# A change to a kernel

A Trainium2 kernel in raw Bass. Each change is traced through the code before it is run; then its result is given, and at the end why.

## The inputs

From the reference program:

~~~python
D_MODEL = 1024
BATCH = 1
SEQ = 512
DEPTH = 1
MEM_LEN = 256
CONV_W = 512
CONV_WIDTH = 3
ATT_HEADS = 8
ATT_DH = 64
ATT_W = ATT_HEADS * ATT_DH
MOBA_BLOCK = 256
MOBA_TOPK = 3
Q_CHUNK = 16
MEM_HEADS = 4
MEM_DH = 128
MEM_W = MEM_HEADS * MEM_DH
NUM_BUCKETS = 32
MAX_EXACT = NUM_BUCKETS // 2
MAX_DISTANCE = 1024
D_FF = 2816
FFN_CONV_WIDTH = 3
N_BRANCHES = 3
RMS_EPS = 1e-6
NEG = -1e30
IN_SPLITS = [CONV_W, CONV_W, CONV_W, ATT_W, ATT_W, ATT_W, MEM_W, D_MODEL, D_MODEL, D_MODEL]
IN_COLS = sum(IN_SPLITS)
IN_OFFSETS = list(np.cumsum(IN_SPLITS)[:-1])
HG_HEADS = 4
HG_DK = 128
HG_DV = 128
HG_WIDTH = HG_HEADS * HG_DV
SA_HEADS = 4
SA_DH = 64
SA_WIDTH = SA_HEADS * SA_DH
MEM_DH_2 = 64
MEM_WIDTH = MEM_HEADS * MEM_DH_2
MIX_WIDTH = HG_WIDTH + SA_WIDTH + MEM_WIDTH
IDX_HEADS = 8
IDX_DH = 64
TOPK_MAX = 256
N_MEM = 256
D_FF_2 = -(-8 * D_MODEL // (3 * 256)) * 256
CHUNK = 64
Q_BLOCK = 128
EPS = 1e-6
IN_WIDTH = sum(IN_SIZES)
f32 = jnp.float32
def setup_inputs(seed=0):
    out = dict(first_inputs(seed))
    for name, value in second_inputs(seed + 1).items():
        if name != "x":
            out[name + "_2"] = value
    return out
def setup_inputs(seed=0):
    import zlib
    import numpy as np
    out = dict(_drawn_inputs(seed))
    spreads = {}
    factors = {'g_mem': 7.573,
     'b_gate': 8.0,
     'ffn_conv_b': 5.857,
     'norm_mix_2': 6.531,
     'norm_mem_2': 41.967,
     'norm_ffn_2': 16.492,
     'hg_out_gain_2': 21.643,
     'sa_q_gain_2': 141.559,
     'sa_k_gain_2': 97.483,
     'mem_q_gain_2': 37.76,
     'mem_k_gain_2': 46.289}
    for name, (base, spread) in spreads.items():
        noise = np.random.default_rng([zlib.crc32(name.encode()), seed]).standard_normal(out[name].shape)
        drawn = base * np.exp(spread * noise) if base else spread * noise
        out[name] = __import__('jax').numpy.asarray(drawn.astype(out[name].dtype))
    for name, factor in factors.items():
        out[name] = (out[name] * factor).astype(out[name].dtype)
    return out
~~~

## The kernel

This version passes the check below. Parts that the changes do not touch are left out, as marked.

~~~python
import math
from contextlib import ExitStack
import numpy as np
import concourse.bass as bass
from concourse import mybir
F32 = mybir.dt.float32
F32R = mybir.dt.float32r
U8 = mybir.dt.uint8
ACT = mybir.ActivationFunctionType
ALU = mybir.AluOpType
AX = mybir.AxisListType
P = 128
D = 1024
KT = D // P
S = 512
TT = S // P
M = 256
MT = M // P
SLOT = 2048
COLS = SLOT // KT
DFF = 2816
FT = DFF // P
HEADS, DH = 8, 64
MHEADS, MDH = 4, 128
NB, NB_EXACT, NB_DIST = 32, 16, 1024
HG, HDK = 4, 128
SAH = 4
# ... lines 28 to 32 left out
LEVELS = 7
VEC = {}
# ... lines 35 to 52 left out
UNITS = ([("mem", h, i, M) for h in range(MHEADS) for i in range(TT)]
         + [("att", h, i, P * (i + 1)) for h in range(HEADS) for i in range(TT)]
         + [("mem_2", h, i, M) for h in range(SAH) for i in range(TT)]
         + [("sa", h, i, P * (i + 1)) for i in range(TT) for h in range(SAH)])
UNIT0 = {"mem": 0, "att": 16, "mem_2": 48, "sa": 64}
# ... lines 58 to 62 left out
NLP = 4
LAG = 3
# ... lines 65 to 70 left out
LOWS = [("mem", KT), ("x", KT), ("turn_mem", 4), ("turn_att", 4), ("conv", 4), ("merged", KT), ("ffn", KT),
        ("mem_2", KT), ("x_2", KT), ("turn_mix", KT), ("ffn_2", KT)]
# ... lines 73 to 80 left out
    def __init__(self, bank, before, ready, load, per=0, ready_per=0):
        self.bank, self.before, self.ready, self.load = bank, before, ready, load
        self.per, self.ready_per = per, ready_per
def plan_banks():
# ... lines 85 to 114 left out
    def attention(kind, n):
        for s in range(n):
            w = UNIT0[kind] + s
            use(("S", w), S_BANKS_2[s % 3] if kind == "mem_2" else S_BANKS[s % 4])
# ... lines 119 to 122 left out
    use(("spread", "mem"), 6)
# ... lines 124 to 126 left out
    attention("mem", MHEADS * TT)
# ... lines 128 to 160 left out
    tiles("self", HG, (4, 5, 6, 7))
    for lv in range(LEVELS):
        tiles(("level", lv), 2, (4 + 2 * (lv % 2), 5 + 2 * (lv % 2)))
    attention("mem_2", 2 * SAH * TT)
# ... lines 165 to 189 left out
def build(nc, A, out):
    slot = plan_banks()
    ctx = ExitStack()
    with ctx:
        base = (nc.sbuf_base + 63) // 64 * 64
        K = 1024
        def at(name, offset, shape, dt=F32):
            return nc.alloc_sbuf_tensor_at(name, [P, *shape], dt, offset=base + offset)
# ... lines 198 to 207 left out
        ssq_mem = at("ssq_mem", 102 * K, [M])
# ... lines 209 to 215 left out
        AR = small + 4352
# ... lines 217 to 219 left out
        memT = at("memT", AR + 48 * K, [KT, M])
        mn_hi = at("mn_hi", AR + 72 * K, [KT, M], F32R)
        mn_lo = at("mn_lo", AR + 80 * K, [KT, M], F32R)
# ... lines 223 to 225 left out
        mk = at("mk", AR + 56 * K, [4, M])
# ... lines 227 to 231 left out
        row = [at(f"row{s}", AR + (80 + 2 * s) * K, [S]) for s in range(NLP)]
        pT = [at(f"pT{s}", AR + (88 + 2 * s) * K, [TT, P]) for s in range(2)]
        rms_mem = at("rms_mem", AR + 92 * K, [M])
# ... lines 235 to 250 left out
        mem2T = at("mem2T", 32 * K, [KT, M])
        mn2_hi = at("mn2_hi", 40 * K, [KT, M], F32R)
        mn2_lo = at("mn2_lo", AR + 88 * K, [KT, M], F32R)
        mix = at("mix", AR, [TT, D])
        g_tok = [at("g_tok0", AR + 64 * K, [TT, COLS]), at("g_tok1", AR + 26 * K, [TT, COLS])]
        abs_z = at("abs_z", AR + 16 * K, [HG * S])
        km_tok = at("km_tok", AR + 24 * K, [MT, M])
        km_sq = at("km_sq", AR + 40 * K, [MT, M])
        kmT = [at("kmT_even", AR + 26 * K, [2, M]), at("kmT_odd", AR + 24 * K, [2, M])]
        vm = at("vm", AR + 28 * K, [MT, M])
        masks = at("masks", AR + 30 * K, [LEVELS + 1, P], U8)
        masks_in = at("masks_in", AR + 48 * K, [LEVELS + 1, P], mybir.dt.int32)
        causal = at("causal", AR + 31 * K, [P])
        iw = at("iw", AR + 31 * K + 512, [TT, IDXH])
        e_last = at("e_last", AR + 31 * K + 640, [HG, TT])
# ... lines 266 to 270 left out
        tok = [at(f"tok{c}", AR + (40 - 20 * c) * K, [TT, M]) for c in range(2)]
        tok_sq = at("tok_sq", AR + 44 * K, [TT, M])
        state = at("state", AR + 80 * K, [TT - 1, HG, HDK])
# ... lines 274 to 277 left out
        sv = at("sv", AR + 68 * K, [TT, M])
        lf = at("lf", AR + 72 * K, [HG * S])
        kk = at("kk", AR + 80 * K, [HG * S])
        qf = at("qf", AR + 88 * K, [HG * S])
        sfx = at("sfx", AR, [HG * S])
        z = [at(f"z{s}", AR + (32 - 24 * s) * K, [HG * S]) for s in range(2)]
        kT = at("kT", AR + 40 * K, [TT - 1, HG, HDK])
        hg_sq = [at(f"hg_sq{s}", AR + (20 + 2 * s) * K, [S]) for s in range(2)]
        th = [at(f"th{s}", AR + (24 + s) * K, [COLS]) for s in range(2)]
# ... lines 287 to 292 stand in the diff
        bank = [ctx.enter_context(nc.psum_tensor(f"bank{b}", [P, 512], F32)) for b in range(8)]
        def sem(name):
            return ctx.enter_context(nc.semaphore(name))
        raw_full = [sem(f"raw_full{s}") for s in range(2)]
        hi_ready = sem("hi_ready")
        lo_ready = sem("lo_ready")
# ... lines 299 to 332 left out
        log_in, log_ready, log_used = sem("log_in"), sem("log_ready"), sem("log_used")
        hq_ready = sem("hq_ready")
        rms_col = sem("rms_col")
        up_ready, low_ready, z_ready, prefix_ready = sem("up_ready"), sem("low_ready"), sem("z_ready"), sem("prefix_ready")
        suffix_ready, kk_ready = sem("suffix_ready"), sem("kk_ready")
        decayed, state_ready = sem("decayed"), sem("state_ready")
# ... lines 339 to 354 left out
        def _(sp):
# ... lines 356 to 379 left out
            def mem_half(c):
                half = slice(c * KT // 2, (c + 1) * KT // 2)
# ... lines 382 to 420 left out
        def _(pool):
# ... lines 422 to 447 left out
            pool.wait_ge(log_used, 1)
# ... lines 449 to 451 left out
        def _(act):
            link = Chain(act, act_step)
            n = {"sq": 0, "heads": 0, "x": 0}
            def ready(key, i=None):
                act.wait_ge(*completion(key, i))
# ... lines 457 to 479 left out
            def raised(hi, src, gain, j):
                nc.scalar.activation(hi, src, ACT.Copy, scale=vcol(gain, j)).then_inc(rounded, 1)
# ... lines 482 to 485 left out
            def tokens_out(name, dst, first=0, count=TT):
                for t in range(first, first + count):
                    ready((name, t))
                    frees((name, t), nc.scalar.activation(dst(t), B((name, t))[:, 0:COLS], ACT.Copy,
                                                          scale=st[:, 5, t % TT:t % TT + 1]))
            def turned(name, tiles, dst, scale=1.0):
                for j in tiles:
                    ready((name, j))
                    nc.scalar.activation(dst(j), B((name, j))[:, :], ACT.Copy, scale=scale).then_inc(rounded, 1)
            def attention(kind, count, between=None):
                rb, tb = (row, pT) if kind in ("mem", "att") else (row_2, pT_2)
                for s in range(count + LAG):
                    if s >= LAG:
                        w = UNIT0[kind] + s - LAG
                        keys = UNITS[w][3]
                        ready(("T", w))
                        if w >= 2:
                            ready(("O", w - 2))
                        frees(("T", w), nc.scalar.activation(
                            tb[w % 2][:, 0:keys // P, :], B(("T", w))[:, 0:keys].rearrange("p (c t) -> p c t", t=P),
                            ACT.Copy))
                    if s < count:
                        w = UNIT0[kind] + s
                        keys = UNITS[w][3]
                        act.wait_ge(neg_max, w + 1)
                        src = rb[w % NLP][:, 0:keys]
                        if UNITS[w][0] in ("mem", "mem_2"):
                            src = B(("S", w))[:, 0:keys]
# ... lines 514 to 519 stand in the diff
                        nc.scalar.activation(rb[w % NLP][:, 0:keys], src, ACT.Exp, bias=mx[:, w % 8, 1:2], scale=scale,
                                             accum_out=mx[:, w % 8, 2:3]).then_inc(exp_ready, 1)
                    if between is not None:
                        between(s)
            def head_squares(src, dst):
                nc.scalar.activation(dst, src, ACT.Square).then_inc(heads_sq, 1)
# ... lines 526 to 554 left out
            for j in range(KT):
# ... lines 556 to 559 left out
                if j == 5:
                    keep_rms("mem", rms_mem, M)
# ... lines 562 to 566 left out
            for m in range(2):
                for t in (2 * m, 2 * m + 1):
                    ready(("mem_v", t))
                    frees(("mem_v", t), nc.scalar.activation(mv[:, t % 2, m * COLS:(m + 1) * COLS],
                                                             B(("mem_v", t))[:, 0:COLS], ACT.Copy,
                                                             scale=st[:, 5, 8 + t % 2:9 + t % 2]))
# ... lines 573 to 586 left out
            attention("mem", MHEADS * TT, value_tiles)
# ... lines 588 to 630 left out
            def up_turn(name, i=None):
                it = 0 if i is None else i + 1
                for m in range(2):
                    if i is not None:
                        round_w(FIRST["up"] + m + 4, i, 2)
                    elif m:
                        round_w(FIRST["up"] + 3)
                    for c in (2 * m, 2 * m + 1):
# ... lines 639 to 643 left out
                        nc.scalar.activation(y[c][:, :], tap[c % 2][:, :], ACT.Identity,
                                             bias=vec[:, bass.ds(j + VEC["ffn_conv_b"], 1)],
                                             scale=vec[:, bass.ds(j + (VEC["ffn_conv_w"] + 2 * 2 * FT), 1)]
# ... lines 647 to 672 left out
            norm_root("down", S + M)
# ... lines 674 to 680 left out
            for t in range(4):
                ready(("mem_kv_2", t))
                dst = km_tok if t < 2 else vm
                frees(("mem_kv_2", t), nc.scalar.activation(dst[:, t % 2, :], B(("mem_kv_2", t))[:, 0:M], ACT.Copy,
                                                            scale=st[:, 5, 10 + t % 2:11 + t % 2]))
# ... lines 686 to 697 left out
            for t in range(TT):
                ins = nc.scalar.activation(iw[:, t, :], B(("iw", 0))[:, t * IDXH:(t + 1) * IDXH], ACT.Copy,
                                           scale=st[:, 5, 4 + t:5 + t])
            frees(("iw", 0), ins)
            round_w(FIRST["hf"])
            for odd in range(2):
                rows_ = slice(64 * odd, 64 * odd + 64)
                for f in range(2):
                    ready(("turn_km", f))
                    ins = nc.scalar.activation(kmT[odd][rows_, f, :], B(("turn_km", f))[rows_, 0:M], ACT.Copy,
                                               scale=vcol("mem_k_gain", 0)[rows_, :])
# ... lines 709 to 716 left out
            def turned_heads(name, dst, gain):
                for f in range(2):
                    ready((name, f))
                    if name == "turn_sk":
                        nc.scalar.activation(dst[0][0:64, f, :], B((name, f))[0:64, :], ACT.Copy,
                                             scale=vcol(gain, 0)[0:64, :])
                        frees((name, f), nc.scalar.activation(dst[1][64:P, f, :], B((name, f))[64:P, :], ACT.Copy,
                                                              scale=vcol(gain, 0)[64:P, :]))
                        continue
                    frees((name, f), nc.scalar.activation(dst[:, f, :], B((name, f))[:, :], ACT.Copy,
                                                              scale=vcol(gain, 0)))
            round_w(FIRST["hf"] + 1)
            for m in range(2):
                round_w(FIRST["hf"] + m + 2)
                for t in (2 * m, 2 * m + 1):
                    wait_own(("hf", t))
                    nc.scalar.activation(abs_z[:, t * S:(t + 1) * S], lf[:, t * S:(t + 1) * S], ACT.Abs
                                         ).then_inc(log_in, 1)
            act.wait_ge(log_in, 4)
            link(nc.scalar.activation(abs_z[:, :], abs_z[:, :], ACT.Exp, scale=-1.0))
            nc.scalar.activation(abs_z[:, :], abs_z[:, :], ACT.Ln, bias=1.0).then_inc(log_ready, 1)
            for m in range(2):
                round_w(FIRST["hq"] + m + 2)
                for t in (2 * m, 2 * m + 1):
                    wait_own(("hq", t))
                    nc.scalar.activation(qf[:, t * S:(t + 1) * S], qf[:, t * S:(t + 1) * S], ACT.Silu
                                         ).then_inc(hq_ready, 1)
            act.wait_ge(relu_used, len(IDX))
            act.wait_ge(log_used, 1)
            nc.scalar.activation(kk[:, :], sfx[:, :], ACT.Exp, scale=-1.0).then_inc(kk_ready, 1)
# ... lines 747 to 753 stand in the diff
                if lv:
                    act.wait_ge(suffix_ready, lv)
                nc.scalar.activation(pairs(z[lv % 2])[:, :, 0, :], pairs(sfx)[:, :, 0, :], ACT.Exp, scale=-1.0
                                     ).then_inc(low_ready, 1)
                for t in range((LEVEL_PRODUCTS[lv - 1] if lv else 0) // KT, LEVEL_PRODUCTS[lv] // KT):
                    name, i = LEVEL_LOADS[t // 4], t % 4
                    dst = (tok[0], tok[1], tok[0], sv)[t // 4]
                    tokens_out(name, lambda t: dst[:, t, :], first=i, count=1)
                    if i == 3 and name != "sv":
                        wait_own((name, 3))
                        head_squares(dst[:, :, :], tok_sq[:, :, :])
                if lv in (0, 3, 5):
# ... lines 766 to 783 stand in the diff
                        ready((("level", LEVELS - 1), 1))
                    tokens_out("hi", lambda t: v_hg[:, t % 4, t // 4 * COLS:(t // 4 + 1) * COLS], first=s // 2 - 1,
                               count=1)
                if s % 2 == 0 and 18 <= s <= 32:
                    t = s // 2 - 9
                    if t == 0:
                        act.wait_ge(half_rms, 1)
                    ready(("hg", t))
                    half_ = st[:, 5, 12 + t % TT:13 + t % TT]
                    nc.scalar.activation(g_tok[t // TT][:, t % TT, :],
                                         B(("hg", t))[:, 0:COLS], ACT.Copy, scale=half_)
                    if t >= 2:
# ... lines 796 to 801 stand in the diff
                    c = s - TAIL
                    ready(("turn_kd", c))
                    frees(("turn_kd", c), nc.scalar.activation(kT[:, c, :, :], B(("turn_kd", c))[:, :]
                                                               .rearrange("p (h d) -> p h d", d=HDK), ACT.Copy))
                if TAIL + 6 <= s < TAIL + 10:
                    c = s - TAIL - 6
# ... lines 808 to 813 left out
                if s == NORM_HG:
                    head_root(HG * TT)
            attention("mem_2", 2 * SAH * TT, value_gate_tail)
# ... lines 817 to 850 left out
        def _(dve):
            link = Chain(dve, dve_step)
            n = {"sum": 0, "root": 0, "low": 0, "heads": 0}
            def ready(key, i=None):
                dve.wait_ge(*completion(key, i))
# ... lines 856 to 865 left out
            def split_part(m, part):
                if part == 0:
                    dve.wait_ge(hi_ready, m + 1)
                cut = slice(part * SLOT // 2, (part + 1) * SLOT // 2)
                ins = nc.vector.tensor_tensor(w_lo[m % 2][:, cut], raw[m % 2][:, cut],
                                              w_hi[m % 2][:, cut].bitcast(F32), ALU.subtract)
# ... lines 872 to 883 left out
            def inverse_root(width):
                n["root"] += 1
                ms, rr, r, half_ = (st[:, x_, 0:width] for x_ in range(4))
                link(nc.vector.tensor_scalar(half_, ms, -0.5, None, ALU.mult))
                dve.wait_ge(root_ready, n["root"])
                link(nc.vector.reciprocal(r, st[:, 1, 0:width]))
                link(nc.vector.tensor_tensor(rr, r, r, ALU.mult))
                link(nc.vector.tensor_tensor(rr, rr, half_, ALU.mult))
                link(nc.vector.scalar_tensor_tensor(out=r, in0=rr, scalar=1.5, in1=r, op0=ALU.add, op1=ALU.mult))
# ... lines 893 to 896 left out
            def norm_scale(name, tokens, keep=None, extra=0):
# ... lines 898 to 905 left out
                if keep is not None:
                    ins = nc.vector.tensor_copy(st[:, 5, keep:keep + tokens // P], st[:, 2, 0:tokens // P])
                    if name == "x_2":
                        link(ins)
# ... lines 910 to 912 left out
            def low_part(lo, src, hi, key=None):
# ... lines 914 to 916 left out
                if key is not None:
                    dve.wait_ge(split, n["low"])
                    dve.sem_inc(bank_free[slot[key].bank], 1)
# ... lines 920 to 924 left out
            def residual(name, src, gain, next_gain, tiles, between=None):
                spread = B(("spread", name))[:, :]
                ready(("spread", name))
                for j in tiles:
# ... lines 929 to 933 left out
                    else:
                        link(ins)
# ... lines 936 to 947 left out
            def times_rms(name, loads, dst, scale=None):
                for m in range(loads):
                    split_w(FIRST[name] + m + 1)
                    for t in (2 * m, 2 * m + 1):
                        ready((name, t))
                        normal(name, t, dst(t), scale)
            def normal(name, t, dst, scale=None, i=None):
                src = B((name, t))[:, :]
                if scale is None:
                    ins = nc.vector.tensor_tensor(dst, src, rms[:, :], ALU.mult)
                else:
                    ins = nc.vector.scalar_tensor_tensor(out=dst, in0=src, scalar=scale, in1=rms[:, :],
                                                         op0=ALU.mult, op1=ALU.mult)
                frees((name, t), ins)
            def attention(kind, count, bias_of, dst, between=None):
                rb = row if kind in ("mem", "att") else row_2
                for s in range(count + LAG + 1):
                    if s < count:
                        w = UNIT0[kind] + s
                        _, h, i, keys = UNITS[w]
                        ready(("S", w))
                        S_ = B(("S", w))[:, 0:keys]
                        scale = -1.0
                        if kind == "mem_2":
                            scale = q_root[:, int(UNITS[w][0] == "mem_2"), 1, SAH * i + h:SAH * i + h + 1]
                        if UNITS[w][0] in ("mem", "mem_2"):
                            link(nc.vector.reduce_max(mx[:, w % 8, 0:1], S_, AX.X))
                            if kind == "mem":
                                scale = -MDH ** -0.5
                        else:
                            if w >= NLP:
                                ready(("T", w - NLP))
                            frees(("S", w), nc.vector.tensor_tensor_reduce(
                                out=rb[w % NLP][:, 0:keys], in0=S_, in1=bias_of(h, i), scale=1.0, scalar=-3e38,
                                op0=ALU.add, op1=ALU.max, accum_out=mx[:, w % 8, 0:1]))
                            wait_free(("S", w))
                        nc.vector.tensor_scalar(mx[:, w % 8, 1:2], mx[:, w % 8, 0:1], scale, None, ALU.mult
                                                ).then_inc(neg_max, 1)
                    if s >= LAG + 1:
                        w = UNIT0[kind] + s - LAG - 1
                        _, h, i, keys = UNITS[w]
                        dve.wait_ge(exp_ready, w + 1)
                        link(nc.vector.reciprocal(mx[:, w % 8, 3:4], mx[:, w % 8, 2:3]))
                        ready(("O", w))
                        d = dst(h, i) if kind != "mem_2" else dst(h, i, UNITS[w][0])
# ... lines 993 to 1010 left out
            for j in range(KT):
                low_gained(mn_lo[:, j, :], memT[:, j, :], "g_mem", mn_hi[:, j, :], j)
                if j in (1, KT // 2):
                    part_ = int(j > 1)
                    cut = slice(part_ * SLOT // 2, (part_ + 1) * SLOT // 2)
                    dve.wait_ge(hi_ready if part_ else hi_half, 1)
                    nc.vector.tensor_tensor(w_lo[0][:, cut], raw[0][:, cut], w_hi[0][:, cut].bitcast(F32), ALU.subtract
# ... lines 1018 to 1020 left out
            token_norm(M, 8, 8)
            for j in range(KT):
# ... lines 1023 to 1025 left out
                if j == 5:
                    split_w(3)
                    dve.wait_ge(bank_free[6], turn(("spread", "mem")) + 1)
                    for t in (2, 3, 0, 1):
                        ready(("mem_k", t))
                        frees(("mem_k", t), nc.vector.tensor_tensor(mk[:, t, :], B(("mem_k", t))[:, 0:M], rms_mem[:, :],
# ... lines 1032 to 1042 left out
            attention("mem", MHEADS * TT, None, lambda h, i: o_tok[:, i, h * MDH:(h + 1) * MDH],
# ... lines 1044 to 1058 left out
            def conv_branch(s):
# ... lines 1060 to 1062 left out
                if s - 1 in CONV_TILE[4:8]:
                    t = CONV_TILE.index(s - 1) - 4
                    link(nc.vector.tensor_scalar(cy[:, t, :], u[:, t % 2, :], vcol("conv_mix_w", 8 + t), None, ALU.mult))
                    for back in (1, 2):
                        link(nc.vector.scalar_tensor_tensor(
# ... lines 1068 to 1075 left out
                elif part_ == 1:
                    wait_free(("cc", t))
                    link(nc.vector.tensor_tensor(cc[:, t, :], cc[:, t, :], rms[:, :], ALU.mult))
# ... lines 1079 to 1081 left out
                else:
                    link(nc.vector.tensor_tensor(cy[:, t, :], cy[:, t, :], rms[:, :], ALU.mult))
# ... lines 1084 to 1092 left out
            with dve.Fori(0, 3) as i:
                link.enter(i, 8)
                for half in range(2):
# ... lines 1096 to 1101 left out
                    for t in range(4):
# ... lines 1103 to 1105 left out
                        link(nc.vector.tensor_tensor(part[t % 2][:, :], B(("branch", c))[:, :], gate[:, t, :],
                                                     ALU.mult))
                        dve.sem_inc(bank_free[4 + t], 1)
# ... lines 1109 to 1111 left out
            link.leave(3)
# ... lines 1113 to 1127 left out
            def up_turn(name, i=None):
                it = 0 if i is None else i + 1
                for m in range(2):
                    if i is not None:
                        split_w(FIRST["up"] + m + 4, i, 2)
                    elif m:
# ... lines 1134 to 1137 left out
                    for c in (2 * m, 2 * m + 1):
# ... lines 1139 to 1141 left out
                        link(nc.vector.scalar_tensor_tensor(
# ... lines 1143 to 1158 left out
            with dve.Fori(0, FT // 2 - 1) as i:
                link.enter(i, 4)
                up_turn("up", i)
            link.leave(FT // 2 - 1)
            dve.wait_ge(a_down, FT + 2)
            for g in range(4):
                for m in range(3):
                    if 3 * g + m + 2 <= 12:
                        split_w(FIRST["down"] + 3 * g + m + 2)
                    if m:
                        j = 2 * g + m - 1
                        low_gained(mn2_lo[:, j, :], mem2T[:, j, :], "norm_mem_2", mn2_hi[:, j, :], j)
                        add_squares(j == 0, M, ssq_mem)
                for j in (2 * g, 2 * g + 1):
                    add_squares(j == 0)
            norm_scale("down", S, extra=M)
# ... lines 1175 to 1187 left out
            def head_norm(src, sq, tokens, keep=None):
# ... lines 1189 to 1192 left out
                link(nc.vector.tensor_reduce(st[:, 0, 0:width], heads(sq), AX.X, ALU.add))
                link(nc.vector.tensor_scalar(st[:, 0, 0:width], st[:, 0, 0:width], 1.0 / 64, EPS, ALU.mult, ALU.add))
                dve.sem_inc(heads_ms, 1)
                inverse_root(width)
                if keep is not None:
                    link(nc.vector.tensor_copy(q_root[:, keep, 0, :], st[:, 2, :]))
                    link(nc.vector.tensor_scalar(q_root[:, keep, 1, :], st[:, 2, :], -1.0, None, ALU.mult))
# ... lines 1200 to 1206 left out
            head_norm(km_tok, km_sq, M)
            link(nc.vector.memset(ik[0][64:P, :], 0.0))
            link(nc.vector.memset(ik[1][0:64, :], 0.0))
            ready(("ik", 0))
            link(nc.vector.tensor_tensor(ik[0][0:64, :], B(("ik", 0))[0:64, :], rms[0:64, :], ALU.mult))
            frees(("ik", 0), nc.vector.tensor_tensor(ik[1][64:P, :], B(("ik", 0))[64:P, :], rms[64:P, :], ALU.mult))
            link(nc.vector.tensor_scalar(vec[:, VEC["sa_q_gain"]:VEC["sa_q_gain"] + 2],
# ... lines 1214 to 1226 left out
            for i in range(1, TT):
                link(nc.vector.tensor_tensor(sel[:, i, P * i:P * (i + 1)], sel[:, i, P * i:P * (i + 1)], causal[:, :],
                                             ALU.add))
            def top_keys(first, last):
                for r in range(first, last):
                    i, step = 1 + r // (TOPK // 8), r % (TOPK // 8)
                    scores = sel[:, i, 0:P * (i + 1)]
                    link(nc.vector.max(st[:, 4, 0:8], scores))
                    link(nc.vector.match_replace(scores, in_to_replace=st[:, 4, 0:8], in_values=scores,
                                                 imm_value=TAKEN))
                    if step == TOPK // 8 - 1:
                        link(nc.vector.tensor_scalar(scores, scores, TAKEN, NEG, ALU.not_equal, ALU.mult))
            for m in range(2):
                if m == 0:
                    split_w(FIRST["hf"] + 1)
                for t in (2 * m, 2 * m + 1):
                    ready(("hf", t))
                    normal("hf", t, lf[:, t * S:(t + 1) * S])
                split_w(FIRST["hf"] + m + 2)
                top_keys(5 * m, 5 * m + 5)
            for m in range(2):
                if m == 0:
                    dve.wait_ge(log_in, 4)
                    dve.wait_ge(log_ready, 1)
                    link(nc.vector.scalar_tensor_tensor(out=sfx[:, :], in0=lf[:, :], scalar=0.0, in1=abs_z[:, :],
                                                        op0=ALU.max, op1=ALU.add))
                    nc.vector.scalar_tensor_tensor(out=lf[:, :], in0=lf[:, :], scalar=0.0, in1=abs_z[:, :],
                                                   op0=ALU.min, op1=ALU.subtract).then_inc(log_used, 1)
                for t in (2 * m, 2 * m + 1):
                    ready(("hq", t))
                    normal("hq", t, qf[:, t * S:(t + 1) * S])
# ... lines 1258 to 1265 stand in the diff
                ready(key)
                frees(key, nc.vector.copy_predicated(
                    aT[:, h, :].rearrange("p (c t) -> p c t", t=P),
                    masks[:, lv, :].unsqueeze(1).to_broadcast([P, TT, P]),
                    B(key)[:, :].rearrange("p (c t) -> p c t", t=P)))
            def keep_level(lv):
                l_ = 1 << lv
                for c in range(2):
                    key = (("level", lv), c)
                    if lv:
                        wait_free((("level", lv - 1), c))
# ... lines 1277 to 1283 left out
            for lv in range(LEVELS):
                half = 1 << lv
                pairs = lambda a: a[:, :].rearrange("p (n two l) -> p n two l", two=2, l=half)
                blocks = HG * S // (2 * half)
                dve.wait_ge(up_ready, lv + 1)
                z_up = pairs(z[lv % 2])[:, :, 1, :]
                nc.vector.tensor_tensor(z_up, z_up, pairs(qf)[:, :, 1, :], ALU.mult).then_inc(z_ready, 1)
                dve.wait_ge(low_ready, lv + 1)
                nc.vector.tensor_tensor(pairs(sfx)[:, :, 0, :], pairs(sfx)[:, :, 0, :],
                                        pairs(lf)[:, :, 1, half - 1:half].to_broadcast([P, blocks, half]),
                                        ALU.subtract).then_inc(suffix_ready, 1)
                dve.wait_ge(suffix_ready, lv + 1)
                nc.vector.tensor_tensor(pairs(lf)[:, :, 1, :], pairs(lf)[:, :, 1, :],
                                        pairs(lf)[:, :, 0, half - 1:half].to_broadcast([P, blocks, half]),
                                        ALU.add).then_inc(prefix_ready, 1)
                if lv == 0:
                    for h in range(HG):
                        keep(h, LEVELS, ("self", h))
                    for h in range(HG):
                        wait_free(("self", h))
                else:
                    keep_level(lv - 1)
                if lv in (1, 3, 5):
                    head_norm(tok[1], tok_sq, S, (0, None, 1)[lv // 2])
                if lv in (1, 4, 6):
# ... lines 1309 to 1323 stand in the diff
                    if c == 0:
                        link(nc.vector.tensor_copy(state[:, 0, :, :], B(("state", 0))[:, :]
                                                   .rearrange("p (h d) -> p h d", d=HDK)))
                    else:
                        for h in range(HG):
                            ins = nc.vector.scalar_tensor_tensor(
                                out=state[:, c, h, :], in0=state[:, c - 1, h, :], scalar=e_last[:, h, c:c + 1],
                                in1=B(("state", c))[:, h * HDK:(h + 1) * HDK], op0=ALU.mult, op1=ALU.add)
                        link(ins)
                    dve.sem_inc(bank_free[slot["state", c].bank], 1)
                    dve.sem_inc(state_ready, 1)
                if TAIL + 6 <= s < TAIL + 10:
                    c = s - TAIL - 6
                    dve.wait_ge(squared, n["sum"] + 1)
                    nc.vector.tensor_reduce(st[:, 0, HG * c:HG * (c + 1)], hg_sq[c % 2][:, :]
                                            .rearrange("p (h d) -> p h d", d=HDK), AX.X, ALU.add).then_inc(summed, 1)
                    n["sum"] += 1
                if s == NORM_HG - 1:
                    dve.wait_ge(summed, n["sum"])
                    link(nc.vector.tensor_scalar(st[:, 0, :], st[:, 0, :], 1.0 / HDK, EPS, ALU.mult, ALU.add))
                    dve.sem_inc(heads_ms, 1)
                    n["heads"] += 1
                if s == NORM_HG:
                    inverse_root(HG * TT)
# ... lines 1348 to 1353 left out
                if NORM_HG + 2 <= s < NORM_HG + 2 + TT:
# ... lines 1355 to 1357 left out
                    for h in range(HG):
                        o_ = mix[:, c, MIX_HG + h * HDK:MIX_HG + (h + 1) * HDK]
                        ins = nc.vector.scalar_tensor_tensor(
                            out=o_, in0=o_, scalar=st[:, 2, HG * c + h:HG * c + h + 1],
                            in1=g_tok[h // 2][:, c, h % 2 * HDK:(h % 2 + 1) * HDK], op0=ALU.mult, op1=ALU.mult)
                    ins.then_inc(hg_scaled, 1)
            attention("mem_2", 2 * SAH * TT, lambda h, i: sel[:, i, 0:P * (i + 1)] if i else causal[:, :],
                      lambda h, i, unit: mix[:, i, (MIX_MEM if unit == "mem_2" else MIX_SA) + h * 64:
                                             (MIX_MEM if unit == "mem_2" else MIX_SA) + (h + 1) * 64],
                      between=value_gate_tail)
            for j in range(KT):
                if 2 <= j < 6:
                    low_gained(mo_lo[:, j, :], B(("turn_mix", j))[:, :], "hg_out_gain", mo_hi[:, j, :], 0)
                    dve.wait_ge(split, n["low"])
                    dve.sem_inc(bank_free[slot["turn_mix", j].bank], 1)
# ... lines 1373 to 1423 left out
        def _(pe):
# ... lines 1425 to 1438 left out
            def feature_tile(o, m, c, ah, al, tokens=S, ktiles=KT, fresh=None, first=True, last=True, kk_=None):
                for kt in range(kk_ or ktiles):
                    if fresh is not None:
                        pe.wait_ge(split, fresh + kt + 1)
                    cs = slice(c * P, (c + 1) * P)
# ... lines 1444 to 1446 left out
            def token_tile(o, m, t, ah, al, lo=0, hi=COLS, fresh=None):
                ts = slice(t * P, (t + 1) * P)
# ... lines 1449 to 1478 left out
            def together(name, first, fresh, norm_name):
                lag = 3
                for step in range(KT + lag):
                    for load in range(2):
# ... lines 1483 to 1490 left out
                        for c in range(2):
                            cs = slice(c * P, (c + 1) * P)
# ... lines 1493 to 1500 left out
            def attention(kind, count, qk, vv, between=None):
                rb, tb = (row, pT) if kind in ("mem", "att") else (row_2, pT_2)
                for s in range(count + LAG + 1):
                    if LAG <= s < count + LAG and UNITS[UNIT0[kind] + s - LAG][0] in ("mem", "mem_2"):
                        u_ = UNIT0[kind] + s - LAG
                        pe.wait_ge(exp_ready, u_ + 1)
                        pe.sem_inc(bank_free[slot["S", u_].bank], 1)
                    if s < count:
                        u_ = UNIT0[kind] + s
                        unit, h, i, keys = UNITS[u_]
                        claim(("S", u_))
                        q_, k_ = qk(h, i, keys) if kind != "mem_2" else qk(unit, h, i, keys)
                        done(("S", u_), nc.tensor.matmul(B(("S", u_))[:, 0:keys], q_, k_, start=True, stop=True))
                    if LAG <= s < count + LAG:
# ... lines 1515 to 1520 stand in the diff
                                                      rb[u_ % NLP][:, c * P:(c + 1) * P], ident[:, :])
                        done(("T", u_), ins)
                    if s >= LAG + 1:
                        u_ = UNIT0[kind] + s - LAG - 1
                        unit, h, i, keys = UNITS[u_]
                        claim(("O", u_))
                        pe.wait_ge(bank_free[slot["T", u_].bank], turn(("T", u_)) + 1)
                        for c in range(keys // P):
                            v_ = vv(h, c) if kind != "mem_2" else vv(unit, h, c)
                            ins = nc.tensor.matmul(B(("O", u_))[:, 0:v_.shape[-1]], tb[u_ % 2][:, c, :], v_,
                                                   start=c == 0, stop=c == keys // P - 1)
                        done(("O", u_), ins)
# ... lines 1533 to 1546 left out
            for kt in range(KT):
# ... lines 1548 to 1550 left out
                for c in range(2):
                    cs = slice(c * P, (c + 1) * P)
                    ins = product(B(("mem_k", c))[:, 0:M], w(0, 1)[:, kt, cs], w(0, 0)[:, kt, cs], mn_hi[:, kt, :],
# ... lines 1554 to 1557 left out
            for c in range(2, 4):
                claim(("mem_k", c))
                done(("mem_k", c), feature_tile(B(("mem_k", c)), 1, c - 2, lambda kt: mn_hi[:, kt, :],
                                                lambda kt: mn_lo[:, kt, :], tokens=M))
            pe.wait_ge(set_up, 2)
            for m in range(2):
                weights(2 + m)
                for t in range(MT):
# ... lines 1566 to 1568 left out
                    if m + t == 0:
                        norm_spread("mem", M)
            for m in range(2):
                weights(FIRST["qm"] + m)
                for c in range(2):
                    key = ("qm", 2 * m + c)
                    claim(key)
                    done(key, feature_tile(B(key), FIRST["qm"] + m, c, *H, fresh=LOW_END["mem"] if m + c == 0 else None))
# ... lines 1577 to 1586 left out
            def value_steps(s):
                for p_ in range(4 * s, 4 * s + 4) if s < MHEADS * TT else ():
                    t, kt = divmod(p_, KT)
                    ld, key, ts = FIRST["v"] + t // TT, ("v", t), slice(t % TT * P, (t % TT + 1) * P)
# ... lines 1591 to 1597 left out
            attention("mem", MHEADS * TT, lambda h, i, keys: (qm[:, h, i * P:(i + 1) * P], mk[:, h, :]),
                      lambda h, c: mv[:, c, h * MDH:(h + 1) * MDH], value_steps)
            def all_read(kind, count):
                for w_ in range(UNIT0[kind] + count - 2, UNIT0[kind] + count):
                    pe.wait_ge(bank_free[slot["O", w_].bank], turn(("O", w_)) + 1)
            all_read("mem", MHEADS * TT)
# ... lines 1604 to 1613 left out
            def conv_steps(s):
                for p_ in range(3 * s, 3 * s + 3) if s < HEADS * TT else ():
                    tile, kt = divmod(p_, KT)
                    ld, key = FIRST["cc"] + tile // 2, (("cc", "cv", "cb")[tile // 4], tile % 4)
                    cs = slice(tile % 2 * P, (tile % 2 + 1) * P)
# ... lines 1619 to 1687 left out
            pe.wait_ge(split, LOW_END["mem_2"])
            for m in range(2):
                weights(FIRST["mem_kv_2"] + m)
                for t in range(MT):
# ... lines 1692 to 1694 left out
                    if m + t == 0:
                        norm_sum("down", S, (ssq, S), (ssq_mem, M))
                    if m == 0 and t == 1:
                        norm_spread("down")
            together("iq", FIRST["iq"], LOW_END["mem_2"], "x_2")
# ... lines 1700 to 1719 left out
            turn_heads("turn_km", km_tok, M)
# ... lines 1721 to 1735 left out
            def level_products(first, last):
                for p_ in range(first, last):
                    t, kt = divmod(p_, KT)
                    ld, key, ts = FIRST["sq"] + t // 4, (LEVEL_LOADS[t // 4], t % 4), slice(t % TT * P, (t % TT + 1) * P)
                    if p_ in TURNS or p_ - 3 in TURNS:
# ... lines 1741 to 1745 left out
                        elif f == 0:
# ... lines 1747 to 1787 left out
            def tail(k):
                if 0 <= k < 3:
                    c = k
                    claim(("turn_kd", c))
                    if c == 0:
                        pe.wait_ge(decayed, 1)
# ... lines 1794 to 1822 left out
            def value_gate_tail(s):
# ... lines 1824 to 1834 left out
                if s in (2 * SAH * TT, 2 * SAH * TT + 1):
                    pe.wait_ge(bank_free[O_BANK], turn(("O", UNIT0["sa"] - 1)) + 1)
# ... lines 1837 to 1870 left out
    for lv in range(LEVELS):
# ... lines 1872 to 1876 left out
def mixed_rows(w):
    hg, sa, mem = w[:HG * HDK], w[HG * HDK:HG * HDK + SAH * 64], w[HG * HDK + SAH * 64:]
# ... lines 1879 to 1935 left out
~~~

## The check

Each version is built for the chip and then run in the instruction-level simulator with its race detector on. The run must end, and the outputs must be finite and agree with the reference within bounds. A version can fail by a data race, a semaphore race, a deadlock, NaN or inf, wrong values, a read of memory that it has not written, or a refusal by the build. The simulator fills memory that was never written with NaN and refuses most reads of bytes that still belong to an earlier tile.

## Change 1, to the kernel above

~~~diff
--- before.py
+++ after.py
@@ -287,6 +287,7 @@
         mo_hi = at("mo_hi", AR + 16 * K, [KT, S], F32R)
         mo_lo = at("mo_lo", AR + 72 * K, [KT, S], F32R)
         aT = at("aT", 96 * K, [HG, TT * P])
+        row_m = [at(f"row_m{s}", AR + (40 + s) * K, [M]) for s in range(NLP)]
         row_2 = [at(f"row_2{s}", AR + (72 + 2 * s) * K, [S]) for s in range(NLP)]
         pT_2 = [at(f"pT_2{s}", AR + (46 + 50 * s) * K, [TT, P]) for s in range(2)]
         assert base + AR + 98 * K <= nc.sbuf_usable_end, (base, AR, nc.sbuf_usable_end)
@@ -514,6 +515,10 @@
                             if w >= NLP:
                                 ready(("T", w - NLP))
                         unit, h, i, _ = UNITS[w]
+                        if unit == "mem_2":
+                            rb = row_m
+                        elif unit == "sa":
+                            rb = row_2
                         scale = MDH ** -0.5 if kind == "mem" else 1.0
                         if kind == "mem_2":
                             scale = q_root[:, int(unit == "mem_2"), 0, SAH * i + h:SAH * i + h + 1]
@@ -747,7 +752,8 @@
             for lv in range(LEVELS):
                 half = 1 << lv
                 pairs = lambda a: a[:, :].rearrange("p (n two l) -> p n two l", two=2, l=half)
-                act.wait_ge(prefix_ready, lv + 1)
+                if lv:
+                    act.wait_ge(prefix_ready, lv)
                 if lv >= 2:
                     ready((("level", lv - 2), 1))
                 nc.scalar.activation(pairs(z[lv % 2])[:, :, 1, :], pairs(lf)[:, :, 1, :], ACT.Exp).then_inc(up_ready, 1)
@@ -766,18 +772,16 @@
                     round_w(FIRST["sq"] + {0: 2, 3: 3, 5: 4}[lv])
                 if lv in (1, 3, 5):
                     head_root(TT * SAH)
+                if lv == LEVELS - 1:
+                    act.wait_ge(suffix_ready, LEVELS)
+                    ready(("self", HG - 1))
+                    nc.scalar.activation(kk[:, :], sfx[:, :], ACT.Exp, scale=-1.0).then_inc(decayed, 1)
                 if lv in (2, 4, 6):
                     name, dst, gain = (("turn_sq", sqT, "sa_q_gain"), ("turn_sk", skT, "sa_k_gain"),
                                        ("turn_mq", mqT, "mem_q_gain"))[lv // 2 - 1]
                     turned_heads(name, dst, gain)
             for t in range(LEVEL_PRODUCTS[LEVELS - 1] // KT, 16):
                 tokens_out("sv", lambda t: sv[:, t, :], first=t % 4, count=1)
-            act.wait_ge(prefix_ready, LEVELS + 1)
-            ready((("level", LEVELS - 2), 1))
-            nc.scalar.activation(z[1][:, :], lf[:, :], ACT.Exp).then_inc(up_ready, 1)
-            act.wait_ge(suffix_ready, LEVELS)
-            ready(("self", HG - 1))
-            nc.scalar.activation(kk[:, :], sfx[:, :], ACT.Exp, scale=-1.0).then_inc(decayed, 1)
             def value_gate_tail(s):
                 if s % 2 == 0 and 2 <= s <= 16:
                     if s == 2:
@@ -796,6 +800,9 @@
                         act.wait_ge(gate_done, t - 1)
                     ins = nc.scalar.activation(th[t % 2][:, :], B(("hg", t))[:, 0:COLS], ACT.Tanh, scale=half_)
                     frees(("hg", t), ins)
+                if s == 1:
+                    act.wait_ge(prefix_ready, LEVELS)
+                    nc.scalar.activation(lf[:, :], lf[:, :], ACT.Exp).then_inc(up_ready, 1)
                 if s in (0, 8, 16, 24):
                     round_w(FIRST["hi"] + s // 8 + 1)
                 if TAIL <= s < TAIL + 3:
@@ -1258,8 +1265,6 @@
                 split_w(FIRST["hq"] + m + 2)
                 top_keys(10 + 5 * m, 15 + 5 * m)
             dve.wait_ge(set_up, 5)
-            dve.wait_ge(log_used, 1)
-            dve.sem_inc(prefix_ready, 1)
             dve.wait_ge(hq_ready, 4)
             nc.vector.tensor_scalar(st[:, 5, 12:16], st[:, 5, 0:4], 0.5, None, ALU.mult).then_inc(half_rms, 1)
             def keep(h, lv, key):
@@ -1309,15 +1314,19 @@
                     split_w(FIRST["sq"] + {1: 2, 4: 3, 6: 4}[lv])
                 top_keys(20 + sum(LEVEL_ROUNDS[:lv]), 20 + sum(LEVEL_ROUNDS[:lv + 1]))
             keep_level(LEVELS - 1)
-            dve.wait_ge(up_ready, LEVELS + 1)
-            nc.vector.tensor_copy(e_last[:, :, :], z[1][:, :].rearrange("p (h c t) -> p h c t", h=HG, t=P)[:, :, :, P - 1])
-            link(nc.vector.tensor_tensor(qf[:, :], qf[:, :], z[1][:, :], ALU.mult))
             def value_gate_tail(s):
                 if 1 <= s <= 28 - sum(LEVEL_ROUNDS):
                     top_keys(19 + sum(LEVEL_ROUNDS) + s, 20 + sum(LEVEL_ROUNDS) + s)
                 for part_ in range(2):
                     if s - part_ in (0, 8, 16, 24):
                         split_part(FIRST["hi"] + (s - part_) // 8 + 1, part_)
+                if s in (4, 6):
+                    if s == 4:
+                        dve.wait_ge(up_ready, LEVELS + 1)
+                        link(nc.vector.tensor_copy(
+                            e_last[:, :, :], lf[:, :].rearrange("p (h c t) -> p h c t", h=HG, t=P)[:, :, :, P - 1]))
+                    cut = slice((s - 4) * S, (s - 2) * S)
+                    link(nc.vector.tensor_tensor(qf[:, cut], qf[:, cut], lf[:, cut], ALU.mult))
                 if TAIL + 3 <= s < TAIL + 6:
                     c = s - TAIL - 3
                     ready(("state", c))
@@ -1515,6 +1524,8 @@
                         u_ = UNIT0[kind] + s - LAG
                         keys = UNITS[u_][3]
                         claim(("T", u_))
+                        if kind == "mem_2":
+                            rb = row_m if UNITS[u_][0] == "mem_2" else row_2
                         pe.wait_ge(exp_ready, u_ + 1)
                         for c in range(keys // P):
                             ins = nc.tensor.transpose(B(("T", u_))[:, c * P:(c + 1) * P],
~~~

### Trace

1. The diff, hunk by hunk.
 - New buffers `row_m[0..3]`, each [P, 256] fp32, 1 KiB, at AR+40K to AR+44K.
 - ACT `attention`: `rb` becomes `row_m` for unit "mem_2" and `row_2` for "sa", inserted after `unit, h, i, _ = UNITS[w]`.
 - ACT level loop: the wait on `prefix_ready` goes from `lv + 1` on every level to `lv`, skipped at 0.
 - ACT: the `kk` exponent with `decayed` moves into level 6; the exponent of `lf` into `z[1]` goes away.
 - ACT `value_gate_tail`: at s == 1, `lf` is exponentiated in place, `up_ready` +1.
 - DVE: the `log_used` wait and the initial `prefix_ready` increment go away.
 - DVE: `e_last` and the `qf` product move from before the attention to s = 4 and s = 6, reading `lf`.
 - PE `attention`: the transpose source `rb` is chosen by unit.

2. `prefix_ready` counts. Formerly the DVE added 1 up front, then 1 per level, and ACT waited for lv + 1. Now level 0 needs nothing, level 3 waits for 3, level 6 for 6, and the exponent at s = 1 waits for 7 (`LEVELS`). The DVE adds one at the end of each prefix step, so after levels 0..2 it holds 3, and after level 6 it holds 7. The counts match.

3. What orders level 0 now? The DVE writes `lf` with `.then_inc(log_used, 1)`. ACT has `act.wait_ge(log_used, 1)` ahead of `kk`, so its first read of `lf` follows that write. The DVE itself reads `lf` in the loop only after `dve.wait_ge(up_ready, lv + 1)`, which at lv = 0 comes from an ACT instruction issued behind the `log_used` wait. The Trainium skill warns that a Vector read after a Vector write is not safe by queue order alone; here the path through ACT and `up_ready` supplies the wait.

4. The `kk` exponent in level 6. It waits for `suffix_ready` 7. The DVE raises that after `dve.wait_ge(low_ready, 7)`, and ACT issues the seventh `low_ready` earlier in the same iteration, so no cycle forms. `ready(("self", HG - 1))` still precedes the overwrite of `kk`. The write of `mix` over `sfx` (both start at AR) begins at DVE s = 4, behind `exp_ready`, which ACT raises later than this read. This move holds.

5. In-place `lf`. By `prefix_ready` 7 the DVE has finished its reads of `lf`: the suffix step is waited on through `suffix_ready` before the prefix step. `up_ready` goes from 7 to 8, and the DVE at s = 4 waits for `LEVELS + 1` = 8. ACT reaches s = 1 needing from the DVE's attention steps `neg_max` of units 48 and 49, issued by the DVE at its s = 0 and 1. No deadlock.

6. `lf` lies at AR+72K to AR+80K, exactly `row_2[0..3]`. Can a row overwrite it too soon? The "mem_2" units now write `row_m`; the first `row_2` write is by the DVE at s = 16 (w = 64). The last read of `lf` is the linked product at s = 6, columns 1024 to 2047; s = 4 covers 0 to 1023. Both are on the DVE and through `link`, so s = 16 comes after.

7. `row_m` against `tok[0]` (AR+40K, 4 KiB) and `kT` (AR+40K, 6 KiB). The `turned_heads` call in level 6 waits for the last `turn_mq` transposes before ACT enters the attention. `kT` is written from s = `TAIL`, whose value is left out, as are some buffer addresses; that overlap is not decided by the printed lines.

8. `rb` on the PE. The switch precedes the transposes and uses `UNITS[u_]`, the very unit transposed. For u_ = 63 it picks `row_m[3]`, for u_ = 64 `row_2[0]`. Correct.

9. `rb` on ACT. Does the switch precede every use? The order in the loop is `src = rb[w % NLP][:, 0:keys]`, then `src = B(("S", w))[:, 0:keys]` for "mem" and "mem_2" only, and afterwards the new `if unit == "mem_2": rb = row_m` / `elif unit == "sa": rb = row_2`. Thus `src` takes `rb` as the previous trip left it.
 - s = 0, w = 48: `rb` is `row_2`, but `src` is replaced by the bank; output to `row_m[0]`. Good.
 - s = 15, w = 63: bank source, output `row_m[3]`, and `rb` stays `row_m`.
 - s = 16, w = 64, ("sa", head 0, i = 0, keys 128): `src` = `row_m[64 % 4]` = `row_m[0][:, 0:128]`. `UNITS[64][0]` is "sa", so no replacement. Then `rb = row_2`, and the output goes to `row_2[0]`.
 - s = 17, w = 65: `rb` is already `row_2`; source and output agree. The same holds to w = 79.

10. What the unit at w = 64 reads. The DVE put the masked scores into `row_2[0]` and their maximum into `mx`. ACT instead reads `row_m[0]`, last written for w = 60 at s = 12: probabilities exp(score − max) of memory attention, between 0 and 1. It is written memory, and 128 columns fit in 256. Is the read unordered? ACT waited at s = 15 on `ready(("T", 60))`, whose transpose followed `exp_ready` 61, so the old write is complete. No race arises there.

11. Effect. The exponent is exp(q_root·p − q_root·max) with p unrelated to the score, and without the causal mask: the −1e30 entries lie in `row_2[0]`, which is overwritten unread. Its sum from `accum_out` normalises it, so query 0, which should see only key 0, averages `sv` over 128 keys. Head 0's selected attention for tokens 0 to 127 is wrong and goes to `mix` and on to the output. Overflow would need a scaled maximum below about −88, which nothing printed indicates; the sum is positive, so the reciprocal is finite.

12. Weighing. The stale `src` at w = 64 happens on every schedule, since it is fixed when the instructions are emitted. The undecided overlap with `kT` hangs on `TAIL` alone. The semaphore counts, the `lf` reuse and the moved exponents hold. The forecast is a run that ends with finite but wrong outputs.

Verdict before the run: it gives wrong values (chance of passing: 4 in 100).

### Result

The version produced NaN or inf.

~~~text
NonfiniteError: dt.float32@row_m0_163_set:[[256, 128], [1, 128]]_acted has 128 nonfinite elements, 0.78125%
~~~

## Trying a fix

Step 9 found it. At w = 64 the read is `row_m0`, 128 partitions by 128 columns; 128 bad elements are 0.78125% of 16384. Likely they are query 0's row: its key-0 maximum is negative enough for the exponent to overflow, which step 11 thought unlikely. `rb` must be chosen before `src`.

~~~diff
--- before.py
+++ after.py
@@ -510,4 +510,6 @@
                         keys = UNITS[w][3]
                         act.wait_ge(neg_max, w + 1)
+                        if kind == "mem_2":
+                            rb = row_m if UNITS[w][0] == "mem_2" else row_2
                         src = rb[w % NLP][:, 0:keys]
                         if UNITS[w][0] in ("mem", "mem_2"):
@@ -516,8 +518,4 @@
                                 ready(("T", w - NLP))
                         unit, h, i, _ = UNITS[w]
-                        if unit == "mem_2":
-                            rb = row_m
-                        elif unit == "sa":
-                            rb = row_2
                         scale = MDH ** -0.5 if kind == "mem" else 1.0
                         if kind == "mem_2":
~~~

At w = 64 `src` becomes `row_2[0]`, which holds the masked scores whose maximum is in `mx`, so no exponent exceeds zero beyond rounding. Output and PE transpose still name the same buffer for every unit. No semaphore count or space total changes. The remaining risk is a fault that the early stop hid: `kT` shares AR+40K with `row_m`, and `TAIL` is left out. A pass is likely. Chance of passing: 85 in 100.

The patched version passed the check.

The pass confirms the operand order as the fault. It does not show which row overflowed or why; the first text marks that as likely. The patch cures the fault with no added wait, gives up no part of the change, and leaves the move of the `lf` exponent in place. No race was found on the bytes that `kT` and `row_m` share, though `TAIL` stays unprinted. The patched version was not run on a chip.

## Why change 1 failed

A slice names the buffer that its Python variable holds when the slice is taken, so the buffer must be selected before that line. This comes from the order of the lines in ACT's `attention`; no wait can correct it. Before the change `rb` was `row_2` for every "mem_2" and "sa" unit, so the order could not matter. A chip would execute the same misdirected read and use wrong weights (not run).

The trace in hindsight. Step 9 reached the faulty read, but step 11 misjudged its effect: "Overflow would need a scaled maximum below about −88, which nothing printed indicates". The printed inputs multiply `sa_q_gain_2` by 141.559 and `sa_k_gain_2` by 97.483, so large scores had to be reckoned with. Early queries of the first tile see few keys, which makes a strongly negative maximum plausible. The base gains are not printed, which leaves the exact size open, but the warning was there.

The same step's "the sum is positive, so the reciprocal is finite" says nothing about an infinite sum. Its "averages `sv` over 128 keys" presumes a finite row. Step 12 ranked "finite but wrong" on this unchecked assumption.

Step 3's claim that ACT's "first read of `lf` follows that write" is also false: ACT reads `lf` earlier for `ACT.Abs`. What follows the `log_used` write is its first read of the rewritten `lf`. The step's ordering conclusion is unaffected, and the patched version passed with that wait as it stood.

To carry over. When a change switches a row buffer inside a loop, check that the switch precedes every use in that trip that is meant for the new buffer. If a softmax exponent then reads data its maximum was not taken from, check the printed gains for overflow before forecasting finite values.
